# A change to a kernel

A Trainium2 kernel in raw Bass for eight cores. Each change is traced through the code before it is run; then its result is given, and at the end why.

## The inputs

From the reference program:

~~~python
D_MODEL = 1024
BATCH = 4
SEQ = 4096
DEPTH = 1
HEAD_DIM_A = 64
N_HEADS_A = 8
WIDTH_A = N_HEADS_A * HEAD_DIM_A
DILATED_BRANCHES = ((128, 1), (512, 4), (2048, 16))
N_HEADS_B = 8
QK_NOPE_DIM = 64
QK_ROPE_DIM = 32
V_HEAD_DIM = 64
QK_HEAD_DIM_B = QK_NOPE_DIM + QK_ROPE_DIM
Q_LORA_RANK = 768
KV_LORA_RANK = 256
WIDTH_B = N_HEADS_B * V_HEAD_DIM
ROPE_THETA = 10000.0
MIX_WIDTH = WIDTH_A + WIDTH_B
D_FF = 4 * D_MODEL
REL_BUCKETS = 32
REL_MAX_DIST = 2048
Q_BLOCK = 128
EPS = 1e-6
IN_SPLITS = (WIDTH_A, WIDTH_A, WIDTH_A, Q_LORA_RANK, KV_LORA_RANK, QK_ROPE_DIM)
IN_WIDTH = sum(IN_SPLITS)
def setup_inputs(seed: int = 0) -> dict:
    key = jax.random.key(seed)
    ks = jax.random.split(key, 20)
    f32 = jnp.float32
    def nrm(k, shape, fan_in):
        return jax.random.normal(k, shape, f32) * (fan_in ** -0.5)
    def gain(k, n):
        return 1.0 + 0.05 * jax.random.normal(k, (n,), f32)
    x = jax.random.normal(ks[0], (BATCH, SEQ, D_MODEL), f32)
    offset = jax.random.randint(ks[1], (BATCH, 1), 0, 1024, dtype=jnp.int32)
    positions = jnp.arange(SEQ, dtype=jnp.int32)[None, :] + offset
    return {
        "x": x,
        "positions": positions,
        "norm_mix_g": gain(ks[2], D_MODEL),
        "w_in": nrm(ks[3], (D_MODEL, IN_WIDTH), D_MODEL),
        "qnorm_a_g": gain(ks[4], HEAD_DIM_A),
        "knorm_a_g": gain(ks[5], HEAD_DIM_A),
        "rel_bias": 0.5 * jax.random.normal(ks[6], (REL_BUCKETS, N_HEADS_A), f32),
        "cq_norm_g": gain(ks[7], Q_LORA_RANK),
        "ckv_norm_g": gain(ks[8], KV_LORA_RANK),
        "w_uq": nrm(ks[9], (Q_LORA_RANK, N_HEADS_B * QK_HEAD_DIM_B), Q_LORA_RANK),
        "w_ukv": nrm(ks[10], (KV_LORA_RANK, N_HEADS_B * (QK_NOPE_DIM + V_HEAD_DIM)), KV_LORA_RANK),
        "qnorm_b_g": gain(ks[11], QK_HEAD_DIM_B),
        "knorm_b_g": gain(ks[12], QK_HEAD_DIM_B),
        "w_o": nrm(ks[13], (MIX_WIDTH, D_MODEL), MIX_WIDTH),
        "norm_ffn_g": gain(ks[14], D_MODEL),
        "w_ff1": nrm(ks[15], (D_MODEL, D_FF), D_MODEL),
        "w_ff2": nrm(ks[16], (D_FF, D_MODEL), D_FF),
    }
~~~

## The kernel

This version passes the check below. Parts that the changes do not touch are left out, as marked.

~~~python
import math
import contextlib
import numpy as np
import concourse.bass as bass
import concourse.mybir as mybir
from concourse.bass_utils import run_bass_kernel_spmd
F32 = mybir.dt.float32
BF16 = mybir.dt.bfloat16
I32 = mybir.dt.int32
AF = mybir.ActivationFunctionType
ALU = mybir.AluOpType
AXX = mybir.AxisListType.X
S = 4096
D = 1024
NOWN = 2048
EPS = 1e-6
LN = 768
LU = LN + 392
ARENA_BYTES = 212800
PI = math.pi
C1 = 6.28125
C2 = 2.0 * math.pi - 6.28125
G_MIX, G_FFN, G_CQ, G_CKV, G_QA, G_KA, G_QB, G_KB = 0, 8, 16, 22, 24, 25, 26, 27
SCALE_A = 0.125
class Arena:
    def __init__(self, ap, cap):
        self.ap = ap
        self.cap = cap
        self.top = 0
    def alloc(self, nbytes):
        off = (self.top + 63) // 64 * 64
        self.top = off + nbytes
        assert self.top <= self.cap, f"arena overflow {self.top} > {self.cap}"
        return off
    def b16(self, n, parts=128):
        off = self.alloc(2 * n)
        return self.ap[0:parts, off // 2: off // 2 + n]
    def f32(self, n, parts=128, dt=F32):
        off = self.alloc(4 * n)
        return self.ap[0:parts, off // 2: off // 2 + 2 * n].bitcast(dt)
class Queue:
    def __init__(self, e):
        self.e = e
        self.known = {}
    def wait_ge(self, sem, value):
        if value > self.known.get(id(sem), 0):
            self.known[id(sem)] = value
            self.e.wait_ge(sem, value)
def r3(ap, b):
    return ap.rearrange("p (a b) -> p a b", b=b)
class Order:
    def __init__(self):
        self.steps = []
        self.uses = [0] * 8
        self.count = {}
        self.due = []
        self.slot = 0
    def add(self, *step):
        self.steps.append(step)
    def use(self, bank):
        self.uses[bank] += 1
        return self.uses[bank] - 1
    def nth(self, what):
        n = self.count.get(what, 0)
        self.count[what] = n + 1
        return n
    def so_far(self, what):
        return self.count.get(what, 0)
    def ring(self, what, banks):
        b = banks[self.nth(what) % len(banks)]
        return b, self.use(b)
    def later(self, slots, fn):
        self.due.append((self.slot + slots, fn))
    def turn(self):
        self.slot += 1
        while True:
            ready = [d for d in self.due if d[0] <= self.slot]
            if not ready:
                return
            self.due = [d for d in self.due if d[0] > self.slot]
            for _, fn in ready:
                fn()
    def settle(self):
        while self.due:
            self.turn()
    def cut(self):
        self.settle()
        done, self.steps = self.steps, []
        return done
SPA = (0, 1)
SPB = (0, 1, 3)
PB = (0, 1, 2, 3)
TB = (4, 5)
def order_proj(O):
    def norm_and_next(n):
        O.add("xn", n)
        if n + 5 < 32:
            O.add("xl", n + 5)
    def rows(s):
        def x(j):
            O.add("x", 4 * s + j)
            O.later(2, lambda: norm_and_next(4 * s + j))
        def tr(j):
            b, u = O.ring("T", TB)
            O.add("tr", 4 * s + j, b, u)
        return [lambda: x(0), lambda: x(1), lambda: (tr(0), x(2)), lambda: (tr(1), x(3)), lambda: tr(2), lambda: tr(3)]
    def normed(tag, s, t):
        b, u = O.ring("P", PB)
        n = O.nth("sq")
        O.add("pj", tag, s, t, b, u)
        O.add("sq", tag, b, u, n)
        def stats():
            O.add("st", tag, s, t, b, u, n, O.use(6), O.nth("stg"))
        O.later(2, stats)
    def ck(s, j):
        b, u = O.ring("P", PB)
        O.add("ck", s, j, b, u)
        def norm():
            O.add("ckn", s, j, b, u)
            if j == 3:
                O.add("krope", s)
        O.later(2, norm)
    def ctr(s):
        b, u = O.ring("T", TB)
        O.add("ctr", s, b, u)
        b, u = O.ring("T", TB)
        O.add("krt", s, b, u)
    stat_use = {}
    def kb(s, t):
        b, u = O.ring("P", PB)
        n = O.nth("kb")
        O.add("kb", s, t, b, u, n, O.nth("stg"))
        def stats():
            if t == 0:
                stat_use[s] = O.nth("stat")
            O.add("kst", s, t, n, stat_use[s])
        O.later(2, stats)
    def va(s, j):
        b, u = O.ring("P", PB)
        O.add("va", s, j, b, u)
    def vb(s, j):
        b, u = O.ring("P", PB)
        O.add("vb", s, j, b, u)
    def cq(M, t):
        b, u = O.ring("P", PB)
        O.add("cq", M, t, b, u)
    def qb(M, j):
        w = 4 * M + j
        b1, u1 = O.ring("P", PB)
        b2, u2 = O.ring("P", PB)
        O.add("qb", M, j, b1, u1, b2, u2)
        def turn_over():
            b, u = O.ring("T", TB)
            O.add("qtr", M, j, b, u)
        O.later(3, lambda: O.add("qr", w))
        O.later(5, lambda: O.add("qn", w))
        O.later(6, turn_over)
    def kb_stats(s):
        O.add("kstf", s, stat_use[s])
        O.later(2, lambda: O.add("kstl", s, stat_use[s]))
    def cq_stats(M):
        u = O.nth("stat")
        O.add("cqs", M, u)
        O.later(2, lambda: O.add("cql", M, u))
    def table(m):
        b, u = O.ring("P", PB)
        O.add("tt", m // 3, m % 3, b, u)
    def slots(s):
        M = s // 2
        own = s % 2 == 0
        out = [lambda j=j: ck(s, j) for j in range(4)]
        out += [lambda t=t: normed("ka", s, t) for t in range(4)]
        out += [lambda: ctr(s)]
        if own:
            out += [lambda t=t: cq(M, t) for t in range(6)]
        else:
            out += [lambda j=j: va(s, j) for j in range(2)]
        out += [lambda t=t: kb(s, t) for t in range(4)]
        out += [lambda j=j: va(s, j) for j in range(0 if own else 2, 4)]
        out += [lambda: kb_stats(s)]
        if own:
            out += [lambda: cq_stats(M)]
        out += [lambda j=j: vb(s, j) for j in range(4)]
        if own:
            for j in range(4):
                out += [lambda j=j: qb(M, j), lambda j=j: normed("qa", s, j)]
        return out
    for n in range(5):
# ... lines 189 to 193 left out
    for s in range(8):
        main = slots(s)
        side = rows(s + 1) if s < 7 else []
        at = [(k + 1) * len(main) // 7 for k in range(len(side))]
        for k, fn in enumerate(main):
            fn()
            O.turn()
            if s == 7 and k == 14:
                O.add("pre")
            for m, side_fn in enumerate(side):
                if at[m] == k + 1:
                    side_fn()
# ... lines 206 to 208 left out
def block(i, other):
    return 8 * (i // 4) + 4 * other + i % 4
def units_near(M):
    out = []
    for slot, parts in ((3, ((0, 0, 0, 4),)), (2, ((1, 0, 1, 4), (-2, 0, 0, 1))),
                        (1, ((2, 0, 2, 4), (-1, 0, 0, 2))), (7, ((0, 1, 0, 2), (2, 1, 2, 4))),
                        (8, ((1, 1, 1, 3), (3, 1, 3, 4), (-1, 1, 0, 1))), (0, ((3, 0, 3, 4),))):
        parts = [(block(4 * M + i, other), i0, i1) for i, other, i0, i1 in parts if 4 * M + i >= 0]
        out.append((min(v[1] for v in parts), slot, parts))
    return out
FAR = ((0, 16), (1, 80))
def units_b(M):
    out = []
    for i in range(8 * M + 8):
        for other in (0, 1):
            out.append((block(i, other), max(0, i - 8 * M), not other and i >= 8 * M))
    return out
def order_attention(O, tiles, lag):
    groups = []
    for kind, load, M, h, units in tiles:
        f = O.nth("f")
        for k, unit in enumerate(units):
            groups.append((kind, load, M, h, f, unit, k == 0, k == len(units) - 1))
    last_use = {}
# ... lines 233 to 235 left out
    def score(k):
        kind, load, M, h, f, unit, first, last = groups[k]
        if first:
            for what in before.get((kind, load, M), ()):
                if what[0][0] == "l":
                    O.later(6, lambda what=what: O.add(*what))
                else:
                    O.add(*what)
        banks = SPB if kind == "b" else SPA
        p = banks[turns[kind] % len(banks)]
        turns[kind] += 1
        ready = last_use.get(p)
        last_use[p] = ("e", k + 1)
        out_of[k] = p
        O.add("S", kind, k, load, M, h, unit, first, p, ready)
    def value(k):
        kind, load, M, h, f, unit, first, last = groups[k]
        if first:
            p = 2 if kind == "b" else 3 - f % 2
            free_for[f] = (p, last_use.get(p))
            last_use[p] = ("o", f + 1)
        p, ready = free_for[f]
        if kind != "f" or last:
            O.add("PV", kind, k, load, M, h, f, unit, first, last, p, ready)
        if last:
            if kind == "f":
                O.add("of", f, k, p, M)
            else:
                d = O.nth("d")
                O.add("oc", kind, f, k, p, M, d)
                end = k == len(groups) - 1
                O.later(1 if end else 10 if kind == "b" else 5, lambda: O.add("rc", d))
                O.later(3 if end else 18 if kind == "b" else 14, lambda: O.add("fm", kind, d, M, h))
    score(0)
    score(1)
    for k in range(len(groups) + lag):
        if k + 2 < len(groups):
            score(k + 2)
        if k < len(groups):
            kind, load, M, h, f, unit, first, last = groups[k]
            O.add("E", kind, k, h, unit, out_of[k])
            if kind != "b":
                O.add("ma", kind, k, O.nth("ma"), load, unit)
            elif unit[2]:
                O.add("mb", k, O.nth("mb"), unit)
        if k >= lag:
            value(k - lag)
        O.turn()
def bring(tile, *steps):
    before.setdefault(tile, []).extend(steps)
before = {}
for _k, _tile in enumerate([("b", 1, 0), ("b", 1, 0), ("b", 2, 0), ("b", 2, 0), ("b", 3, 0), ("b", 3, 0), ("b", 4, 0)]):
    bring(_tile, ("lp", 0, _k))
for _k, _tile in enumerate([("b", 5, 0), ("b", 5, 0), ("b", 6, 0), ("b", 6, 0), ("b", 7, 0), ("f", 0, 0), ("f", 0, 2)]):
    bring(_tile, ("lp", 1, _k))
for _p in (2, 3):
    for _k, _tile in enumerate([("f", 0), ("f", 0), ("f", 1), ("f", 2), ("f", 3), ("n", 0), ("n", 1)]):
        bring((_tile[0], _p - 1, _tile[1]), ("lp", _p, _k))
for _h in range(4, 8):
    bring(("b", _h - 3, 0), ("lb", _h))
bring(("n", 3, 0), ("lb", 8))
bring(("n", 3, 1), ("lb", 9))
bring(("b", 15, 1), ("lx",))
for _k, _tile in enumerate([("b", 2, 0), ("b", 3, 0), ("b", 6, 0), ("b", 7, 0)]):
    bring(_tile, ("lt", _k))
for _k in range(2):
    bring(("b", 4, 0), ("tn", 0, _k))
    bring(("b", 6, 0), ("tn", 1, _k))
    bring(("f", 1, 1 + 2 * _k), ("tn", 2, _k))
    bring(("f", 2, 1 + 2 * _k), ("tn", 3, _k))
    bring(("b", 5 + _k, 0), ("tp", 0, _k))
    for _p in range(3):
        bring(("n", _p, 1 + _k), ("tp", _p + 1, _k))
for _h in range(8):
    bring(("b", 8 + _h, 1), ("w", _h))
    if 0 < _h < 7:
        bring(("b", 8 + _h, 1), ("lb", 9 + _h))
def order_ffn(O):
    for i in range(16 + 3):
        if i < 16:
            for half in range(2):
                b, u = O.ring("wo", PB)
                O.add("wo", i, half, b, u)
            O.add("hx", i)
        if i >= 3:
            b, u = O.ring("T", TB)
            O.add("htr", i - 3, b, u)
        O.turn()
        if i in (5, 9, 13):
            O.add("w2", i // 4 - 1)
    for g in range(3, 8):
# ... lines 327 to 337 left out
def build_program():
    nc = bass.Bass("TRN2", target_bir_lowering=False)
    def din(name, shape, dt=F32):
        return nc.dram_tensor(name, list(shape), dt, kind="ExternalInput").ap()
    def scratch(name, shape, dt=BF16):
        return nc.dram_tensor(name, list(shape), dt, kind="Internal").ap()
# ... lines 344 to 354 left out
    onesblk_d = din("onesblk", [128, 128])
    oh_d = din("onehot", [32, LU])
    tri_d = din("tri", [128, 128])
    seen_d = din("seen", [128, 32])
    postm_d = din("pos_tm", [128, 32], I32)
    invf_d = din("invf_row", [128, 16])
    out_d = nc.dram_tensor("out", [NOWN, D], F32, kind="ExternalOutput").ap()
    uscr = scratch("uscr", [8, 128, LU])
    ka_d = scratch("ka_d", [4, 128, S])
    qa_d = scratch("qa_d", [4, 128, NOWN])
# ... lines 365 to 372 left out
    O = Order()
# ... lines 374 to 382 left out
    NSTG = 6
    NOSB = 4
    with contextlib.ExitStack() as es:
        arena_t = es.enter_context(nc.sbuf_tensor("arena", [128, ARENA_BYTES // 2], BF16))
        pairT = [es.enter_context(nc.psum_tensor(f"pp{i}", [128, 1024], F32)) for i in range(4)]
        def sem(name):
            return es.enter_context(nc.semaphore(name))
# ... lines 390 to 394 left out
        w_ck, w_ka, w_cq, w_ukv_in, w_va, w_uq_in, w_qa = (sem(n) for n in (
            "w_ck", "w_ka", "w_cq", "w_ukv_in", "w_va", "w_uq_in", "w_qa"))
        rb_in, oh_in, rb_exp, eb_done = sem("rb_in"), sem("oh_in"), sem("rb_exp"), sem("eb_done")
        ust_out, tt_dve, tt_act = [sem(f"ust_out{i}") for i in range(2)], sem("tt_dve"), sem("tt_act")
        prep, trig_done, tab_done = sem("prep"), sem("trig_done"), sem("tab_done")
        x_in = [sem(f"x_in{i}") for i in range(5)]
        x_ss, x_ln, x_rs, xs_done = sem("x_ss"), sem("x_ln"), sem("x_rs"), sem("xs_done")
        sq_done, rs_done = sem("sq_done"), sem("rs_done")
        stg_out = [sem(f"stg_out{i}") for i in range(NSTG)]
        ck_ss, ck_ln, ck_rs, kr_raw = sem("ck_ss"), sem("ck_ln"), sem("ck_rs"), sem("kr_raw")
        kr_tmp, kr_rot, krs_out = sem("kr_tmp"), sem("kr_rot"), sem("krs_out")
        stat_free = sem("stat_free")
        kb_sq, kst_done, ssk_ln, rk_done = sem("kb_sq"), sem("kst_done"), sem("ssk_ln"), sem("rk_done")
        va_out = [sem(f"va_out{i}") for i in range(2)]
        vb_out = [sem(f"vb_out{i}") for i in range(2)]
        va_one, vb_one = sem("va_one"), sem("vb_one")
        cq_sq, cqs_done, rq_ln, rq_done = sem("cq_sq"), sem("cqs_done"), sem("rq_ln"), sem("rq_done")
        q_sq, q_tmp, q_rope, q_red, q_ln, q_rs, q_n, qb_out = (sem(n) for n in (
            "q_sq", "q_tmp", "q_rope", "q_red", "q_ln", "q_rs", "q_n", "qb_out"))
        lb_in = [sem(f"lb_in{i}") for i in range(4)]
        lc_in = [sem(f"lc_in{i}") for i in range(2)]
        la_in = [sem(f"la_in{i}") for i in range(2)]
        lv_in = [sem(f"lv_in{i}") for i in range(2)]
        lt_in = [sem(f"lt_in{i}") for i in range(2)]
        lk_in = [sem(f"lk_in{i}") for i in range(2)]
        tp_done, tn_tmp, tn_done = sem("tp_done"), sem("tn_tmp"), sem("tn_done")
        s_full, e_done, ma_done, mb_done, pv_done = sem("s_full"), sem("e_done"), sem("ma_done"), sem("mb_done"), sem("pv_done")
        oc_done, den_in, rc_done, rd_out, fm_done = sem("oc_done"), [sem(f"den_in{i}") for i in range(2)], sem("rc_done"), sem("rd_out"), sem("fm_done")
        rb_bc = [sem(f"rb_bc{i}") for i in range(2)]
        w1_in = [sem(f"w1_in{g}") for g in range(8)]
        w2_in = [sem(f"w2_in{g}") for g in range(8)]
        wo_in = sem("wo_in")
        hx_in = [sem(f"hx_in{i}") for i in range(6)]
        hs_out = [sem(f"hs_out{i}") for i in range(6)]
        h_ss, h_ln, h_rs, hs_done = sem("h_ss"), sem("h_ln"), sem("h_rs"), sem("hs_done")
        hid_done = sem("hid_done")
        ho_in = [sem(f"ho_in{i}") for i in range(2)]
        o_out = [sem(f"o_out{i}") for i in range(2)]
        A = Arena(arena_t, ARENA_BYTES)
        ident, onesblk, tri = A.b16(128), A.b16(128), A.b16(128)
        gcols = A.f32(32)
        ones1 = A.b16(1)
        MIX_BYTES, KV_BYTES, W1_BYTES = 32768, 28800, 81920
        gkn, seen = A.f32(1), A.f32(32)
        rkB3 = r3(A.f32(256), 8)
        small = A.f32(16)
        base = (A.top + 63) // 64 * 64
# ... lines 442 to 489 left out
        relb, eb = st.f32(8, parts=32), st.b16(8 * 128, parts=32)
        ust = [st.b16(LU) for _ in range(2)]
        oh = st.b16(LU, parts=32)
        st.top = trig_at
        ang, nf, tt_ = st.f32(512), st.f32(512), st.f32(512)
# ... lines 495 to 503 left out
        KV = []
        for i in range(2):
            KV.append(dict(K=A.b16(S, parts=96), Q=A.b16(1024, parts=96),
                           V=r3(A.b16(32 * 65), 65)))
# ... lines 508 to 514 left out
        KVh = [dict(K=KV[i % 2]["K"][:, 2048 * (i // 2):2048 * (i // 2 + 1)], V=KV[i % 2]["V"][:, 16 * (i // 2):16 * (i // 2 + 1), :],
                    Q=KV[i]["Q"] if i < 2 else Qx[i - 2]) for i in range(4)]
# ... lines 517 to 526 left out
        PA = []
        A.top = kv_end
        for i in range(2):
            PA.append(dict(K=A.b16(S), Q=A.b16(NOWN), V=r3(A.b16(32 * 130), 130),
                           VF=A.b16(2 * 16 * 130).rearrange("p (t r d) -> p t r d", t=2, r=16, d=130),
                           nr3=r3(A.b16(2 * 640), 640), fr3=r3(A.b16(2 * 384), 384),
                           TT3=r3(A.b16(2 * 12 * 128), 12 * 128), TF4=A.b16(2 * 2 * 128).rearrange("p (t h c) -> p t h c", t=2, h=2)))
        assert A.top <= w1_end
# ... lines 535 to 550 left out
        def pe_p(q, e):
            for t in plan_p:
                k = t[0]
                if k == "tt":
                    _, h, n, b, u = t
                    w = min(512, LU - n * 512)
                    q.wait_ge(oh_in, 16)
                    q.wait_ge(eb_done, 1)
# ... lines 559 to 579 left out
                elif k == "pj":
# ... lines 581 to 585 left out
                    W = Wka3 if tag == "ka" else Wqa3
# ... lines 587 to 685 left out
        def pair_ready(q, ready):
            if ready:
                q.wait_ge(e_done if ready[0] == "e" else oc_done, ready[1])
        def head_buf(load):
            return KVh[load % 4] if load < 8 else KV[load % 2]
        def pe_a(q, e):
# ... lines 692 to 694 left out
            for t in plan_a:
                k = t[0]
                if k == "S":
# ... lines 698 to 708 left out
                    if kind == "n":
                        P = PA[load % 2]
                        for n, i0, i1 in unit[2]:
                            for hd in range(2):
                                rows = slice(hd * 64, hd * 64 + 64)
                                mm = e.matmul(pairs[p][:, hd * 512 + i0 * 128:hd * 512 + i1 * 128],
                                              lhsT=P["K"][rows, n * 128:(n + 1) * 128],
                                              rhs=P["Q"][rows, M * 512 + i0 * 128:M * 512 + i1 * 128], start=True, stop=True)
                    elif kind == "f":
                        P = PA[load % 2]
                        half, c0 = unit
                        for j in range(4):
                            for hd in range(2):
                                rows = slice(hd * 64, hd * 64 + 64)
                                res = slice((4 * M + j) * 8, (4 * M + j) * 8 + 8)
                                mm = e.matmul(pairs[p][:, hd * 512 + j * 128 + c0:hd * 512 + (j + 1) * 128],
                                              lhsT=KF3[rows, 4 * M + j, half * 128:(half + 1) * 128],
                                              rhs=r3(P["Q"], 128)[rows, c0 // 8:16, res], start=True, stop=True)
                    else:
                        n, i0, _ = unit
                        P = head_buf(load)
# ... lines 730 to 733 left out
                elif k == "PV":
# ... lines 735 to 738 left out
                    if kind == "n":
                        q.wait_ge(ma_done, mask_of[g] + 1)
                        q.wait_ge(lv_in[load % 2], 32 * (load // 2 + 1))
                        for n, i0, i1 in unit[2]:
                            for hd in range(2):
                                mm = e.matmul(ot[0:65, hd * 512 + i0 * 128:hd * 512 + i1 * 128],
                                              lhsT=PA[load % 2]["V"][:, n, hd * 65:(hd + 1) * 65],
                                              rhs=pb3[g % 6][:, hd, i0 * 128:i1 * 128], start=first, stop=last)
                        mm.then_inc(pv_done, 1)
                    elif kind == "f":
                        q.wait_ge(ma_done, mask_of[g] + 1)
                        for j in range(4):
                            for half, c0 in FAR:
                                for hd in range(2):
                                    mm = e.matmul(ot[0:65, hd * 512 + j * 128 + c0:hd * 512 + (j + 1) * 128],
                                                  lhsT=PA[load % 2]["VF"][:, half, 4 * M + j, hd * 65:(hd + 1) * 65],
                                                  rhs=pb3[(g - 1 + half) % 6][:, hd, j * 128 + c0:(j + 1) * 128],
                                                  start=half == 0, stop=half == 1)
                        mm.then_inc(pv_done, 2)
# ... lines 758 to 770 left out
        def w2_rows(f):
            return W2a3[:, f, :] if f < 8 else W2b3[:, f - 8, :] if f < 24 else W2c3[:, f - 24, :]
# ... lines 773 to 815 left out
        def act_p(q, e):
            for t in plan_p:
                k = t[0]
                if k == "tab":
                    for n, dst in enumerate((sin_tm, cos_tm)):
                        q.wait_ge(prep, prep_end[n])
                        e.activation(out=dst, in_=rrs[n], func=AF.Sin).then_inc(trig_done, 1)
# ... lines 823 to 965 left out
        def dve_trig(q, e):
            at = [0]
            def done(i):
                i.then_inc(prep, 1)
                at[0] += 1
                q.wait_ge(prep, at[0])
                return at[0]
            q.wait_ge(con_sp, 80)
            done(e.tensor_copy(out=ptf, in_=pti))
            done(e.tensor_tensor(out=r3(ang, 16), in0=ptf.unsqueeze(2).to_broadcast([128, 32, 16]),
                                 in1=invf_row.unsqueeze(1).to_broadcast([128, 32, 16]), op=ALU.mult))
            for n, shift in enumerate((0.0, PI / 2)):
                rr = rrs[n]
                done(e.tensor_scalar(out=posi, in0=ang, scalar1=1.0 / (2 * PI), scalar2=0.5 + shift / (2 * PI),
# ... lines 980 to 1009 left out
        def dve_p(q, e):
            e.memset(ones1, 1.0).then_inc(con_ms, 1)
            dve_trig(q, e)
            for t in plan_p:
# ... lines 1014 to 1016 left out
                elif k == "tt" and t[2] != 1:
                    _, h, n, b, u = t
                    w = min(512, LU - n * 512)
                    q.wait_ge(full[b], u + 1)
                    if h >= 2:
# ... lines 1022 to 1040 left out
                elif k == "va":
                    _, s, j, b, u = t
                    q.wait_ge(full[b], u + 1)
                    if s >= 2:
                        q.wait_ge(va_out[s % 2], VA_OUT * (s // 2))
                    dst = VaS[s % 2][:, :, j, :].rearrange("p a (h d) -> p a h d", d=65)[:, :, :, 0:64]
                    e.tensor_copy(out=dst, in_=ps[b].rearrange("p (a h d) -> p a h d", h=2, d=64)).then_inc(free[b], 1)
# ... lines 1048 to 1111 left out
        def dve_a(q, e):
            q.wait_ge(qb_out, 64)
            for t in plan_a:
                k = t[0]
                if k == "ma":
                    _, kind, g, m, load, unit = t
                    P = PA[load % 2]
                    q.wait_ge(e_done, g + 1)
                    q.wait_ge(tn_done, 2 * load + 2)
                    if kind == "n":
                        i0, slot, _ = unit
                        pv = pb3[g % 6][:, :, i0 * 128:512]
                        e.tensor_tensor(out=pv, in0=pv, in1=P["TT3"][:, :, (slot + i0) * 128:(slot + 4) * 128],
                                        op=ALU.mult).then_inc(ma_done, 1)
                    else:
                        half, c0 = unit
                        p0 = pb3[g % 6][:, 0, c0:128]
                        pv = bass.AP(p0.tensor, p0.offset, [list(p0.ap[0]), [512, 2], [128, 4], [1, 128 - c0]])
                        t0 = P["TF4"][:, half, 0, c0:128]
                        tv = bass.AP(t0.tensor, t0.offset, [list(t0.ap[0]), [128, 2], [0, 4], [1, 128 - c0]])
                        e.tensor_tensor(out=pv, in0=pv, in1=tv, op=ALU.mult).then_inc(ma_done, 1)
                elif k == "tn":
                    _, pair, hd = t
                    P = PA[pair % 2]
                    if pair >= 2:
                        q.wait_ge(ma_done, pair_ma[pair - 2])
                    else:
                        stage_1_over(q)
                    q.wait_ge(lt_in[pair % 2], LT_NEED * (pair // 2 + 1))
                    for half in range(2):
                        f0 = r3(P["fr3"][:, hd, 256 * half:256 + 128 * half], 16)[:, :, 0:8]
                        e.tensor_copy(out=r3(P["TF4"][:, half, hd, 64 * half:128], 8), in_=f0)
                    near = P["nr3"][:, hd, :].rearrange("p (d a r) -> p d r a", a=8, r=16)
                    T = P["TT3"][:, hd, :]
                    n0 = 2 * (2 * pair + hd)
                    for slot, d0, n in ((0, 0, 3), (7, 1, 2)):
                        e.tensor_copy(out=T[:, slot * 128:(slot + n) * 128].rearrange("p (d r a) -> p d r a", r=16, a=8),
                                      in_=near[:, d0:d0 + 2 * n - 1:2]).then_inc(tn_tmp, 1)
                    e.memset(T[:, 768:896], 0.0)
                    q.wait_ge(tn_tmp, n0 + 2)
                    e.tensor_copy(out=T[:, 384:768], in_=T[:, 0:384])
                    e.tensor_copy(out=T[:, 1408:1536], in_=T[:, 896:1024])
                    e.tensor_copy(out=T[:, 1152:1408], in_=T[:, 896:1152]).then_inc(tn_done, 1)
                elif k == "mb":
                    _, g, m, unit = t
                    i0 = unit[1]
                    pv = pb3[g % 6].rearrange("p a b -> p (a b)")[:, i0 * 128:(i0 + 1) * 128]
                    q.wait_ge(e_done, g + 1)
                    e.tensor_tensor(out=pv, in0=pv, in1=tri, op=ALU.mult).then_inc(mb_done, 1)
                elif k == "of":
                    _, f, g, p, rt = t
                    q.wait_ge(pv_done, g + 1)
# ... lines 1164 to 1167 left out
                elif k == "oc":
# ... lines 1169 to 1175 left out
                    else:
                        q.wait_ge(oc_done, f)
                        i0 = 0 if M else 2
                        if not M:
                            e.tensor_copy(out=r3(osb[d % NOSB], 512)[:, :, 0:256], in_=r3(pairs[p][0:65, :], 512)[:, :, 0:256])
                        for hd in range(2):
                            cols = slice(hd * 512 + i0 * 128, hd * 512 + 512)
                            far = Ofar3[:, hd, :].rearrange("p (r i a) -> p i r a", r=16, a=8)[:, 4 * M + i0:4 * M + 4]
                            add = e.tensor_tensor(out=osb[d % NOSB][:, cols].rearrange("p (i r a) -> p i r a", r=16, a=8),
                                                  in0=pairs[p][0:65, cols].rearrange("p (i r a) -> p i r a", r=16, a=8),
                                                  in1=far, op=ALU.add)
                        add.then_inc(oc_done, 1)
                elif k == "rc":
                    d = t[1]
                    q.wait_ge(den_in[d % 2], 16 * (d // 2 + 1))
# ... lines 1191 to 1230 left out
        def gp_p(q, e):
# ... lines 1232 to 1234 left out
            def w_cols(W3, c0, c1, done):
                e.dma_start(out=W3, in_=w_in[:, c0:c1].rearrange("(k p) c -> p k c", p=128)).then_inc(done, 16)
# ... lines 1237 to 1247 left out
            for t in plan_p:
# ... lines 1249 to 1254 left out
                elif k == "krope":
                    s = t[1]
                    n0 = 4 * s
                    q.wait_ge(tab_done, 23)
                    q.wait_ge(kr_raw, n0 + 4)
                    if s:
                        q.wait_ge(full[krt_use[s - 1][0]], krt_use[s - 1][1] + 1)
                        q.wait_ge(kr_rot, s)
                    e.tensor_tensor(out=krm3, in0=krw3, in1=CAk3[:, n0:n0 + 4, :], op=ALU.mult).then_inc(kr_tmp, 1)
                    e.tensor_tensor(out=krt3[:, :, 0:16], in0=krw3[:, :, 16:32], in1=SBk3[:, n0:n0 + 4, 0:16],
                                    op=ALU.mult).then_inc(kr_tmp, 1)
                    e.tensor_tensor(out=krt3[:, :, 16:32], in0=krw3[:, :, 0:16], in1=SBk3[:, n0:n0 + 4, 16:32],
                                    op=ALU.mult).then_inc(kr_tmp, 1)
                    q.wait_ge(kr_tmp, 3 * s + 3)
                    e.tensor_tensor(out=krr3, in0=krm3, in1=krt3, op=ALU.add).then_inc(kr_rot, 1)
                elif k == "va" and t[2] == 0:
                    s = t[1]
                    if s >= 2:
                        q.wait_ge(va_out[s % 2], VA_OUT * (s // 2))
                    one = VaS[s % 2].rearrange("p a n (h d) -> p a n h d", d=65)[:, :, :, :, 64]
                    e.tensor_copy(out=one, in_=seen[:, 4 * s:4 * s + 4].unsqueeze(1).unsqueeze(3).to_broadcast([128, 4, 4, 2])).then_inc(va_one, 1)
# ... lines 1276 to 1303 left out
        def gp_finish(q, e, t):
            _, kind, d, M, h = t
            q.wait_ge(rb_bc[d % 2], 16 * (d // 2 + 1))
            for half in range(2):
                hc = slice(half * 512, (half + 1) * 512)
                if kind == "n":
                    dst = mixA3[half * 64:half * 64 + 64, h, M * 512:(M + 1) * 512]
                else:
                    dst = mixB3[(h % 2) * 64:(h % 2) * 64 + 64, h // 2, M * 1024 + half * 512:M * 1024 + (half + 1) * 512]
                q.wait_ge(fm_done, 2 * d + half)
                e.tensor_tensor(out=dst, in0=osb[d % NOSB][0:64, hc], in1=rbc[d % 2][:, hc], op=ALU.mult).then_inc(fm_done, 1)
        def gp_tables(q, e, pair, part):
            P = PA[pair % 2]
            q.wait_ge(lk_in[pair % 2], 32 * (pair // 2 + 1))
            if pair:
                q.wait_ge(s_full, far_end[pair - 1] + 1)
            for b0 in (16 * part, 16 * part + 8):
                kf = e.tensor_copy(out=r3(KF3.rearrange("p r c -> p (r c)"), 8).rearrange("p (r b) a -> p b r a", b=32)[:, b0:b0 + 8],
                                   in_=P["K"].rearrange("p (b r a) -> p b r a", r=16, a=8)[:, b0:b0 + 8])
            kf.then_inc(tp_done, 1)
        def gp_a(q, e):
            pieces = finished = 0
            stage_1_over(q)
            for t in plan_a:
                if t[0] == "fm":
                    q.wait_ge(tp_done, pieces)
                    if t[2] == n_div - 1:
# ... lines 1331 to 1373 left out
        def stage_1_over(q):
            for b in range(7):
                q.wait_ge(full[b], uses_p[b])
                q.wait_ge(free[b], uses_p[b])
            q.wait_ge(stat_free, uses_stat)
            q.wait_ge(rk_done, 8)
            q.wait_ge(xs_done, 32)
            for i in range(NSTG):
                q.wait_ge(stg_out[i], 16 * len(range(i, n_stg, NSTG)))
            for i in range(2):
                q.wait_ge(va_out[i], 4 * VA_OUT)
                q.wait_ge(vb_out[i], 64)
                q.wait_ge(ust_out[i], 64)
            q.wait_ge(krs_out, 128)
            q.wait_ge(qb_out, 64)
        def load_piece(q, e, pair, piece):
            P, i = PA[pair % 2], pair % 2
            if piece < 2:
                cols = slice(2048 * piece, 2048 * piece + 2048)
                e.dma_start(out=P["K"][:, cols], in_=ka_d[pair][:, cols]).then_inc(lk_in[i], 16)
            elif piece == 2:
                e.dma_start(out=P["Q"], in_=qa_d[pair]).then_inc(la_in[i], 16)
            elif piece < 5:
                half = piece - 3
                e.dma_start(out=P["VF"][:, half].rearrange("p r d -> p (r d)"),
                            in_=vf_d[pair][128 * half:128 * half + 128, :]).then_inc(la_in[i], 16)
            else:
                nb = slice(16 * (piece - 5), 16 * (piece - 4))
                e.dma_start(out=P["V"][:, nb, :], in_=va_d[pair][:, nb, :]).then_inc(lv_in[i], 16)
        def load_tables(q, e, pair):
            P, d = PA[pair % 2], lt_in[pair % 2]
            for hd in range(2):
                u0 = (2 * pair + hd) * 128 * LU
                e.dma_start(out=P["nr3"][:, hd, :],
                            in_=bass.AP(uscr.tensor, u0 + 127, [[8 * LU - 1, 16], [LU - 16, 8], [1, 640]])).then_inc(d, 16)
                for c in range(8):
                    half, n0 = c // 4, 32 * (c % 4)
                    y0 = 128 + 128 * half - 64 * (c // 2) + 8 * (c % 2)
                    w = 128 if half else 256
                    e.dma_start(out=P["fr3"][n0:n0 + 32, hd, 256 * half:256 * half + w],
                                in_=bass.AP(uscr.tensor, u0 + n0 * LU + LN + y0,
                                            [[8 * LU - 16, 4], [LU - 1, 8], [1, w]])).then_inc(d, 16)
        def load_head(q, e, load):
            M, h = load // 8, load % 8
            d, P = (lc_in[load % 2] if M else lb_in[load % 4]), head_buf(load)
            nb = 16 * (M + 1)
            r0 = (h % 2) * 64
            e.dma_start(out=P["Q"], in_=qb_d[h][:, M * 1024:(M + 1) * 1024]).then_inc(d, 16)
            e.dma_start(out=P["K"][0:64, 0:nb * 128], in_=kb_d[h // 2][r0:r0 + 64, 0:nb * 128]).then_inc(d, 16)
            e.dma_start(out=P["K"][64:96, 0:nb * 128], in_=kr_d[:, 0:nb * 128]).then_inc(d, 16)
            e.dma_start(out=P["V"][:, 0:nb, :], in_=vb_d[h][:, 0:nb, :]).then_inc(d, 16)
        def sp_p(q, e):
            e.dma_start(out=relb, in_=relb_d).then_inc(rb_in, 16)
            for dst, src in ((pti, postm_d), (invf_row, invf_d), (gcols, gcols_d), (grow, grow_d)):
                e.dma_start(out=dst, in_=src).then_inc(con_sp, 16)
            e.dma_start(out=seen, in_=seen_d).then_inc(con_sp, 16)
            for t in plan_p:
                k = t[0]
                if k == "xl":
                    n = t[1]
                    q.wait_ge(xs_done, n - 4)
                    e.dma_start(out=xbuf[n % 5], in_=xr[n * 128:(n + 1) * 128, :]).then_inc(x_in[n % 5], 16)
                elif k == "tt" and t[2] == 2:
                    _, h, n, b, u = t
                    for bb, uu in tt_use[h]:
                        q.wait_ge(free[bb], uu + 1)
                    e.dma_start(out=uscr[h], in_=ust[h % 2]).then_inc(ust_out[h % 2], 16)
                elif k == "st":
                    _, tag, s, ft, b, u, n, u6, sn = t
# ... lines 1443 to 1453 left out
                elif k == "va":
# ... lines 1455 to 1457 left out
                    for pair in range(4):
                        dst = bass.AP(vf_d.tensor, (pair * 32 + 4 * s + j) * 128 * 130, [[130, 16], [16 * 130, 8], [1, 130]])
                        e.dma_start(out=dst, in_=VaS[s % 2][:, pair, j, :]).then_inc(va_out[s % 2], 16)
                    if j == 3:
# ... lines 1462 to 1469 left out
                    _, M, j, b, u = t
                    for bb, uu in qtr_use[M]:
                        q.wait_ge(free[bb], uu + 1)
                    e.dma_start(out=qb_d[:, :, M * 512:(M + 1) * 512].rearrange("h p c -> p h c"), in_=QbS3).then_inc(qb_out, 16)
                elif k == "pre":
                    q.wait_ge(full[qb_end[3][0]], qb_end[3][1] + 1)
                    q.wait_ge(full[x_end[6][0]], x_end[6][1] + 1)
                    for i in range(NSTG):
                        q.wait_ge(stg_out[i], 16 * len(range(i, half_stg, NSTG)))
                    q.wait_ge(krs_out, 64)
                    for i in range(2):
                        q.wait_ge(vb_out[i], 32)
                    q.wait_ge(qb_out, 64)
                    for load in range(4):
                        load_head(q, e, load)
        def sp_a(q, e):
            for t in plan_a:
                k = t[0]
                if k == "lb":
                    load = t[1]
                    q.wait_ge(pv_done, head_end[load - 4 if load < 8 else load - 2] + 1)
                    load_head(q, e, load)
                elif k == "lt":
                    pair = t[1]
                    stage_1_over(q)
                    if pair >= 2:
                        q.wait_ge(tn_done, 2 * (pair - 1))
                    load_tables(q, e, pair)
                elif k == "oc":
                    _, kind, f, g, p, M, d = t
                    q.wait_ge(oc_done, f + 1)
                    q.wait_ge(rc_done, d - 1)
                    e.dma_start(out=den[d % 2], in_=osb[d % NOSB][64:65, :]).then_inc(den_in[d % 2], 16)
                elif k == "rc":
                    d = t[1]
                    q.wait_ge(rc_done, d + 1)
                    e.dma_start(out=rd_d[d].rearrange("(p c) -> p c", c=8), in_=rcp[d % 2]).then_inc(rd_out, 16)
                    q.wait_ge(rd_out, 16 * (d + 1))
                    q.wait_ge(fm_done, 2 * (d - 1))
                    e.dma_start(out=rbc[d % 2], in_=bass.AP(rd_d.tensor, d * 1024, [[0, 64], [1, 1024]])).then_inc(rb_bc[d % 2], 16)
                else:
                    sp_c(q, e, t)
            for j in range(2):
                q.wait_ge(o_out[j], 128)
        def sp_c(q, e, t):
            k = t[0]
            if k in ("lx", "hx"):
                i = t[1] if k == "hx" else None
                for v in range(6) if k == "lx" else (i + 4,):
                    if (v < 6) == (k == "lx") and v < 16:
                        if v < 6:
                            q.wait_ge(oc_done, far_out)
                            q.wait_ge(s_full, far_end[3] + 1)
                        else:
                            q.wait_ge(hs_out[v % 6], 16 * (v // 6))
                            q.wait_ge(hs_done, v - 5)
                        row = (v // 4) * 1024 + (v % 4) * 128
                        e.dma_start(out=wt[v % 6], in_=xr[row:row + 128, :]).then_inc(hx_in[v % 6], 16)
                if k == "lx":
                    return
                q.wait_ge(free[wo_bank[i, 0][0]], wo_bank[i, 0][1] + 1)
# ... lines 1531 to 1554 left out
        st_bank = {t[6]: t[4:6] for t in every if t[0] == "st"}
        x_end = {}
        for t in plan_p:
            if t[0] in ("pj", "va"):
                x_end[t[1 if t[0] == "va" else 2]] = t[-2:]
        ck_bank = {t[1:3]: t[3:5] for t in every if t[0] == "ck"}
        ctr_use = {t[1]: t[2:4] for t in every if t[0] == "ctr"}
        krt_use = {t[1]: t[2:4] for t in every if t[0] == "krt"}
        vb_end = {t[1]: t[3:5] for t in every if t[0] == "vb"}
        qb_end = {t[1]: t[5:7] for t in every if t[0] == "qb"}
        qtr_bank = {4 * t[1] + t[2]: t[3:5] for t in every if t[0] == "qtr"}
        tt_use, va_use, vb_use, qtr_use = {}, {}, {}, {}
        for t in plan_p:
            if t[0] in ("tt", "va", "vb", "qtr"):
                {"tt": tt_use, "va": va_use, "vb": vb_use, "qtr": qtr_use}[t[0]].setdefault(t[1], []).append(t[3:5])
        pair_end = {t[3]: t[2] for t in plan_a if t[0] == "PV" and t[1] == "n"}
        head_end = {t[3]: t[2] for t in plan_a if t[0] == "PV" and t[1] == "b"}
        mask_of = {t[1]: t[2] for t in plan_a if t[0] == "mb"}
        mask_of.update({t[2]: t[3] for t in plan_a if t[0] == "ma"})
        lo_last = [8 * ((8 * M + 3) // 4) + 4 + 3 for M in range(2)]
        half_stg = 1 + max(t[-1] for t in plan_p if t[0] == "kb" and t[1] == 3)
        far_end = {t[3]: t[2] for t in plan_a if t[0] == "S" and t[1] == "f"}
        pair_ma = {t[4]: t[3] + 1 for t in plan_a if t[0] == "ma"}
        LT_NEED, VA_OUT = 16 * 2 * 9, 16 * 17
        n_stg = O.so_far("stg")
        n_groups = sum(t[0] == "E" for t in plan_a)
        n_out, n_div = O.so_far("f"), O.so_far("d")
        last_fm = plan_a.index([t for t in plan_a if t[0] == "fm"][-1])
        rows_ahead = sum(t[0] == "hx" for t in plan_a[:last_fm])
        far_out = max(t[2] for t in plan_a if t[0] == "oc" and t[1] == "n") + 1
        wo_bank = {t[1:3]: t[3:5] for t in plan_a if t[0] == "wo"}
        htr_bank = {t[1]: t[2:4] for t in plan_a if t[0] == "htr"}
        dn_bank = {t[1:4]: t[4:6] for t in plan_a if t[0] == "dn"}
        def halves(i0):
            return [(i0, 4), (4, 8)] if i0 < 4 else [(i0, 8)]
        def program(e, *stages):
            q = Queue(e)
            for stage in stages:
                stage(q, e)
        with nc.Block() as block:
            @block.tensor
            def _(e):
                program(e, pe_p, pe_a)
            @block.scalar
            def _(e):
                program(e, act_p, act_a)
            @block.vector
            def _(e):
                program(e, dve_p, dve_a)
            @block.gpsimd
            def _(e):
                program(e, gp_p, gp_a)
            @block.sync
            def _(e):
                program(e, sp_p, sp_a)
    return nc
def t5_bucket(dist):
    dist = np.asarray(dist, dtype=np.int64)
    max_exact = 16
    safe = np.maximum(dist, 1).astype(np.float32)
    large = max_exact + (np.log(safe / max_exact) / math.log(2048 / max_exact) * (32 - max_exact)).astype(np.int64)
    large = np.minimum(large, 31)
    return np.where(dist < max_exact, dist, large).astype(np.int32)
TAU = np.array([16 * (n % 8) + n // 8 for n in range(128)])
def static_consts():
    o = np.arange(513)
    mult = ((o <= 128).astype(np.float32) + (o % 4 == 0).astype(np.float32) + (o % 16 == 0).astype(np.float32))
    oh = np.zeros((32, LU), np.float32)
    oh[t5_bucket(o), o + 127] = mult
    m = np.arange(33, 129)
    oh[t5_bucket(16 * m), LN + 128 + m] = 1.0
    tri = (TAU[None, :] >= TAU[:, None]).astype(np.float32)
    return oh, tri
def block_order(p):
    out = []
    for M in range(4):
        out += [2 * i + p for i in range(4 * M, 4 * M + 4)]
        out += [2 * i if p else 2 * i - 1 for i in range(4 * M, 4 * M + 4)]
    return out
def make_in_maps(inp):
# ... lines 1635 to 1642 left out
    gcols[:, 24] = np.tile(np.asarray(inp["qnorm_a_g"], f32), 2)
    gcols[:, 25] = np.tile(np.asarray(inp["knorm_a_g"], f32), 2)
    gcols[:, 26] = np.tile(np.asarray(inp["qnorm_b_g"], f32)[0:64], 2)
    gcols[:, 27] = np.tile(np.asarray(inp["knorm_b_g"], f32)[0:64], 2)
# ... lines 1647 to 1652 left out
    shared = dict(
# ... lines 1654 to 1656 left out
        gcols=gcols, grow=np.ascontiguousarray(np.tile(grow[None, :], (128, 1))),
        rel_bias=np.ascontiguousarray(inp["rel_bias"], f32), ident=np.eye(128, dtype=f32), onesblk=onesblk,
        onehot=oh, tri=tri, invf_row=np.ascontiguousarray(np.tile(inv_freq[None, :], (128, 1))))
    maps = []
    for c in range(8):
# ... lines 1662 to 1666 left out
        m.update(xr=np.concatenate([zx if k < 0 else xb[k] for k in order]),
                 pos_tm=np.ascontiguousarray(np.stack([zp if k < 0 else pb[k] for k in order], axis=1)),
                 seen=np.ascontiguousarray(np.tile(np.array([k >= 0 for k in order], f32)[None, :], (128, 1))))
        maps.append(m)
    return maps
_CACHE = {}
# ... lines 1673 to 1687 left out
~~~

## The check

Each version is built for the chip and then run in the instruction-level simulator with its race detector on. The run must end, and the outputs must be finite and agree with the reference within bounds. A version can fail by a data race, a semaphore race, a deadlock, NaN or inf, wrong values, a read of memory that it has not written, or a refusal by the build. The simulator fills memory that was never written with NaN and refuses most reads of bytes that still belong to an earlier tile.

## Change 1, to the kernel above

~~~diff
--- before.py
+++ after.py
@@ -264,8 +264,9 @@
                 d = O.nth("d")
                 O.add("oc", kind, f, k, p, M, d)
                 end = k == len(groups) - 1
-                O.later(1 if end else 10 if kind == "b" else 5, lambda: O.add("rc", d))
-                O.later(3 if end else 18 if kind == "b" else 14, lambda: O.add("fm", kind, d, M, h))
+                O.later(1 if end else 16 if kind == "b" else 9, lambda: O.add("rc", d))
+                O.later(2 if end else 20 if kind == "b" else 11, lambda: O.add("rb", d))
+                O.later(3 if end else 26 if kind == "b" else 18, lambda: O.add("fm", kind, d, M, h))
     score(0)
     score(1)
     for k in range(len(groups) + lag):
@@ -296,11 +297,11 @@
 bring(("n", 3, 0), ("lb", 8))
 bring(("n", 3, 1), ("lb", 9))
 bring(("b", 15, 1), ("lx",))
-for _k, _tile in enumerate([("b", 2, 0), ("b", 3, 0), ("b", 6, 0), ("b", 7, 0)]):
-    bring(_tile, ("lt", _k))
+for _k, _tile in enumerate([("b", 1, 0), ("b", 2, 0), ("b", 3, 0), ("b", 4, 0), ("b", 5, 0), ("b", 6, 0), ("b", 7, 0), ("f", 0, 0)]):
+    bring(_tile, ("lt", _k // 2, _k % 2))
 for _k in range(2):
-    bring(("b", 4, 0), ("tn", 0, _k))
-    bring(("b", 6, 0), ("tn", 1, _k))
+    bring(("b", 3 + _k, 0), ("tn", 0, _k))
+    bring(("b", 5 + _k, 0), ("tn", 1, _k))
     bring(("f", 1, 1 + 2 * _k), ("tn", 2, _k))
     bring(("f", 2, 1 + 2 * _k), ("tn", 3, _k))
     bring(("b", 5 + _k, 0), ("tp", 0, _k))
@@ -1137,7 +1138,7 @@
                         q.wait_ge(ma_done, pair_ma[pair - 2])
                     else:
                         stage_1_over(q)
-                    q.wait_ge(lt_in[pair % 2], LT_NEED * (pair // 2 + 1))
+                    q.wait_ge(lt_in[pair % 2], LT_NEED * (2 * (pair // 2) + hd + 1))
                     for half in range(2):
                         f0 = r3(P["fr3"][:, hd, 256 * half:256 + 128 * half], 16)[:, :, 0:8]
                         e.tensor_copy(out=r3(P["TF4"][:, half, hd, 64 * half:128], 8), in_=f0)
@@ -1400,19 +1401,18 @@
             else:
                 nb = slice(16 * (piece - 5), 16 * (piece - 4))
                 e.dma_start(out=P["V"][:, nb, :], in_=va_d[pair][:, nb, :]).then_inc(lv_in[i], 16)
-        def load_tables(q, e, pair):
+        def load_table(q, e, pair, hd):
             P, d = PA[pair % 2], lt_in[pair % 2]
-            for hd in range(2):
-                u0 = (2 * pair + hd) * 128 * LU
-                e.dma_start(out=P["nr3"][:, hd, :],
-                            in_=bass.AP(uscr.tensor, u0 + 127, [[8 * LU - 1, 16], [LU - 16, 8], [1, 640]])).then_inc(d, 16)
-                for c in range(8):
-                    half, n0 = c // 4, 32 * (c % 4)
-                    y0 = 128 + 128 * half - 64 * (c // 2) + 8 * (c % 2)
-                    w = 128 if half else 256
-                    e.dma_start(out=P["fr3"][n0:n0 + 32, hd, 256 * half:256 * half + w],
-                                in_=bass.AP(uscr.tensor, u0 + n0 * LU + LN + y0,
-                                            [[8 * LU - 16, 4], [LU - 1, 8], [1, w]])).then_inc(d, 16)
+            u0 = (2 * pair + hd) * 128 * LU
+            e.dma_start(out=P["nr3"][:, hd, :],
+                        in_=bass.AP(uscr.tensor, u0 + 127, [[8 * LU - 1, 16], [LU - 16, 8], [1, 640]])).then_inc(d, 16)
+            for c in range(8):
+                half, n0 = c // 4, 32 * (c % 4)
+                y0 = 128 + 128 * half - 64 * (c // 2) + 8 * (c % 2)
+                w = 128 if half else 256
+                e.dma_start(out=P["fr3"][n0:n0 + 32, hd, 256 * half:256 * half + w],
+                            in_=bass.AP(uscr.tensor, u0 + n0 * LU + LN + y0,
+                                        [[8 * LU - 16, 4], [LU - 1, 8], [1, w]])).then_inc(d, 16)
         def load_head(q, e, load):
             M, h = load // 8, load % 8
             d, P = (lc_in[load % 2] if M else lb_in[load % 4]), head_buf(load)
@@ -1490,11 +1490,11 @@
                     q.wait_ge(pv_done, head_end[load - 4 if load < 8 else load - 2] + 1)
                     load_head(q, e, load)
                 elif k == "lt":
-                    pair = t[1]
+                    _, pair, hd = t
                     stage_1_over(q)
                     if pair >= 2:
                         q.wait_ge(tn_done, 2 * (pair - 1))
-                    load_tables(q, e, pair)
+                    load_table(q, e, pair, hd)
                 elif k == "oc":
                     _, kind, f, g, p, M, d = t
                     q.wait_ge(oc_done, f + 1)
@@ -1504,6 +1504,8 @@
                     d = t[1]
                     q.wait_ge(rc_done, d + 1)
                     e.dma_start(out=rd_d[d].rearrange("(p c) -> p c", c=8), in_=rcp[d % 2]).then_inc(rd_out, 16)
+                elif k == "rb":
+                    d = t[1]
                     q.wait_ge(rd_out, 16 * (d + 1))
                     q.wait_ge(fm_done, 2 * (d - 1))
                     e.dma_start(out=rbc[d % 2], in_=bass.AP(rd_d.tensor, d * 1024, [[0, 64], [1, 1024]])).then_inc(rb_bc[d % 2], 16)
@@ -1575,7 +1577,7 @@
         half_stg = 1 + max(t[-1] for t in plan_p if t[0] == "kb" and t[1] == 3)
         far_end = {t[3]: t[2] for t in plan_a if t[0] == "S" and t[1] == "f"}
         pair_ma = {t[4]: t[3] + 1 for t in plan_a if t[0] == "ma"}
-        LT_NEED, VA_OUT = 16 * 2 * 9, 16 * 17
+        LT_NEED, VA_OUT = 16 * 9, 16 * 17
         n_stg = O.so_far("stg")
         n_groups = sum(t[0] == "E" for t in plan_a)
         n_out, n_div = O.so_far("f"), O.so_far("d")
~~~

### Trace

1. The hunks, in order.
 - order_attention: the delay of "rc" changes (10 to 16 for kind b, 5 to 9 for n), "rb" is a new step, and "fm" moves to 26/18. This touches den, rcp, rd_d, rbc, osb and the semaphores den_in, rc_done, rd_out, rb_bc, fm_done.
 - bring list: four "lt" steps become eight, each with a head index. "tn" for pairs 0 and 1 is spread over two tiles each.
 - dve_a "tn": the threshold on lt_in[pair % 2] becomes per head.
 - load_tables becomes load_table, with one head per call (nr3 and fr3 of that head).
 - sp_a "lt": unpacks pair and hd.
 - sp_a "rc"/"rb": the rd_out wait, the fm_done wait and the rbc load move into "rb".
 - LT_NEED: 288 becomes 144.

2. Delays for kind b at M = 0. `units_b(0)` gives 8 × 2 = 16 units, so "oc" of d at slot s is followed by "oc" of d+1 at s+16. "rc" of d is due at s+16 and is emitted by the `O.turn()` that ends iteration s+15, just before "oc" of d+1. On SP, "oc" of d+1 executes `q.wait_ge(rc_done, d + 1 - 1)`, which needs only the rc of d−1. Then "rb" d comes at s+20 and "fm" d at s+26, while the next "rc" comes at s+32. The order per d is therefore oc, rc, rb, fm. No cycle appears here.

3. Delays for kind n. A near tile has 6 units and a far tile 2. If they alternate, "oc" steps are 8 slots apart. Then rc is at s+9, rb at s+11, the next rc at s+17 and fm at s+18. The "oc" of d+2 at s+16 waits `rc_done` ≥ d+1, met by the rc of d at s+9. "rb" d waits fm_done ≥ 2(d−1), which is the fm of d−2, emitted at s−16+18 = s+2. If near tiles follow each other at 6 slots, that fm is at s+6 and still precedes. The true tile list is in lines left out.

4. From the last b tile to a near tile: can steps swap? Take oc d (b) at s and oc d+1 (n) at s+8. The rc steps fall at s+16 and s+17, then rb d+1 at s+19 and rb d at s+20. SP would wait rd_out ≥ 16(d+2) first. Both stores are already issued by then, so the full count means both landed, and rb d's smaller wait is already known to `Queue`. rb d+1 also waits fm_done ≥ 2d, the fm of d−1 at s+10. The fm steps both fall at s+26, d first because its entry was registered first. The swap does no harm. The final tile uses 1, 2 and 3 slots, in the right order.

5. Does the moved rbc load lose a guard? `rb` keeps both `q.wait_ge(rd_out, 16 * (d + 1))` and `q.wait_ge(fm_done, 2 * (d - 1))` in front of the load. The DVE code for "rc" past den_in is left out, so the guard on rcp reuse cannot be read there. osb has four buffers against a delay of 26 slots; its guard in "oc" is also left out.

6. The new load schedule. The list gives lt(0,0) at tile b1, lt(0,1) at b2, lt(1,0) at b3, lt(1,1) at b4, lt(2,0) at b5, lt(2,1) at b6, lt(3,0) at b7 and lt(3,1) at f(0,0). Each is delayed by 6 slots by the "l" branch in score. tn(0,0) is at b3 and tn(0,1) at b4; tn(1,0) is at b5 and tn(1,1) at b6. A b tile has 16 groups, so lt(0,1), six slots into b2's load point, precedes tn(0,0) by about ten slots in plan order.

7. Buffer reuse by pairs 2 and 3. lt(2,0) waits `tn_done` ≥ 2(2−1) = 2, both heads of pair 0, given at b4, before b5. lt(3,0) and lt(3,1) wait tn_done ≥ 4, given at b6. No overwrite of nr3 or fr3 before their reads, and no cycle: those tn steps depend only on earlier loads.

8. Indices. `load_table` writes nr3[:, hd, :] once and fr3 in eight pieces: 9 DMAs, 9 × 16 = 144 = LT_NEED. The values for lt_in[0] are: pair 0 hd 0 waits 144, hd 1 waits 288; pair 2 hd 0 waits 144·3 = 432, hd 1 waits 576. lt_in[1] has the same series for pairs 1 and 3. The totals agree with the 36 DMAs on each semaphore, so no wait is starved.

9. Is a wait of 144 met only by head 0's nine DMAs? SP issues lt(0,0), incrementing lt_in[0], and later lt(0,1), incrementing the same lt_in[0]. Lines on SP between them: "oc" waits oc_done and rc_done, "rc" waits rc_done, and "lt" waits stage 1's semaphores. None names lt_in. The first printed wait on lt_in is `q.wait_ge(lt_in[pair % 2], LT_NEED * (2 * (pair // 2) + hd + 1))` on DVE at tn(0,0), and lt(0,1) does not wait for that either: its tn_done wait exists only for `pair >= 2`. So 18 DMAs, worth 288, can be in flight against a threshold of 144.

10. Does issue order on SP save it? The Trainium skill's page on DMA bandwidth and descriptors says completion is not FIFO per issuing engine, and that when DMAs in flight share a semaphore, early completions of a later one can fill the count of an earlier one; it calls for one semaphore per in-flight slot. Here some of head 1's increments can raise lt_in[0] to 144 while one of head 0's pieces is still missing. The fr3 pieces of 32 partitions and the nr3 load of 128 rows differ in shape, so they need not finish in order. Time makes the mix unlikely, since lt(0,1) is issued a tile later, but no instruction orders it.

11. Compare the former wait. 288 was the full sum of pair 0's 18 DMAs, and pair 2's loads came only after tn_done ≥ 2, which follows that wait. Every increment outstanding was needed. The new 288 at tn(0,1) is still a full sum; the new 144 is not. The pattern repeats at tn(1,0) with lt(1,1) issued at b4 before b5, at 432 for pair 2 (lt(2,0) at b5, lt(2,1) at b6, tn(2,0) only at f(1,1)), and for pair 3.

12. Consequence at the reader. After the 144 wait, tn(0,0) copies P["fr3"][:, 0, ...] to TF4 and nr3[:, 0, :] to TT3. Those reads have no other order with the loads, so the unordered bytes follow from the ambiguous wait; the root is the semaphore.

13. Weighing. The rc/rb/fm rearrangement closes on counts, and the table counts add up. What remains is the threshold of 144 on a semaphore that head 1's DMAs also increment before the wait is passed, at four places and in every schedule of the plan. The forecast is a semaphore race first met at tn(0,0); a data race on fr3 or nr3 is the second reading of the same fault.

Verdict before the run: it fails with a semaphore race (chance of passing: 9 in 100).

### Result

The version failed with a semaphore race.

~~~text
SemaphoreRace: DVE (I-13023) waits for semaphore $194 lt_in0 >= 144, which can be met by SP (I-15528) (incremented it to 16), SP (I-15529) (incremented it to 32), SP (I-15530) (incremented it to 48), SP (I-15531) (incremented it to 64), SP (I-15532) (incremented it to 80), SP (I-15533) (incremented it to 96), SP (I-15534) (incremented it to 112), SP (I-15535) (incremented it to 128), SP (I-15536) (incremented it to 144) and also by SP (I-15536) (incremented it to 144), SP (I-15546) (incremented it to 160), SP (I-15547) (incremented it to 176), SP (I-15548) (incremented it to 192), SP (I-15549) (incremented it to 208), SP (I-15550) (incremented it to 224), SP (I-15551) (incremented it to 240), SP (I-15552) (incremented it to 256), SP (I-15553) (incremented it to 272): on hardware the wait may pass after either.
~~~

## Trying a fix

Steps 9 to 11 found it: I-13023 is tn(0,0)'s wait for 144 on lt_in0; I-15528 to I-15536 are lt(0,0), and I-15546 to I-15553 belong to lt(0,1). The wait must demand the pair's full 288. The rd_out stores that would overlap under the spacing step 4 assumed get an order too.

~~~diff
--- before.py
+++ after.py
@@ -1139,5 +1139,5 @@
                     else:
                         stage_1_over(q)
-                    q.wait_ge(lt_in[pair % 2], LT_NEED * (2 * (pair // 2) + hd + 1))
+                    q.wait_ge(lt_in[pair % 2], 2 * LT_NEED * (pair // 2 + 1))
                     for half in range(2):
                         f0 = r3(P["fr3"][:, hd, 256 * half:256 + 128 * half], 16)[:, :, 0:8]
@@ -1504,4 +1504,5 @@
                     d = t[1]
                     q.wait_ge(rc_done, d + 1)
+                    q.wait_ge(rd_out, 16 * d)
                     e.dma_start(out=rd_d[d].rearrange("(p c) -> p c", c=8), in_=rcp[d % 2]).then_inc(rd_out, 16)
                 elif k == "rb":
~~~

Waits of 288 and 576 need all 18 or 36 DMAs, and the next pair on that semaphore loads only after tn_done. Both heads' loads precede the first tn in plan order, so nothing starves, and no semaphore is added. The rd_out wait asks only for stores already issued. The left-out tile list and DVE guards on rcp and osb remain the risk for the new delays. Chance of passing: 85 in 100.

The patched version passed the check.

The pass confirms the whole-pair sum for `lt_in`; the patched version was not run on a chip. That cures the fault with more order than needed: `tn` of head 0 again awaits head 1's loads, giving up the per-head wait, while the split loads stay. "The wait must demand" is too strong: a semaphore per head would also serve. No message named `rd_out`, and no run tested its hunk alone, so it remains a precaution.

## Why change 1 failed

The deciding rule is in the Trainium skill's DMA page: DMAs in flight on one semaphore can fill a count before an earlier one has landed, so a threshold proves a load only when every increment on that semaphore that it does not count is ordered after the wait or after the increments that it counts. Before the change these lines were protected by the whole-pair sum and by the `tn_done` wait ahead of the next pair's loads. A chip could read unlanded `nr3` or `fr3` bytes; how often is not shown.

The trace in hindsight. Steps 9 to 11 decided it. Step 9's list of SP steps between the two loads is incomplete: the `lb` step brought at b2, with its wait on `pv_done`, also stands there; it does not name `lt_in` either, so the conclusion holds. The numbers of steps 8 and 11 hold on recount, 432 for pair 2's head 0 included. The data race on `fr3` or `nr3` that step 13 gives as a second reading would be a consequence of the same wait; the message does not report it, and the patched version showed none. Steps 3 and 5 rested on left-out lines, and so did the spacing of 8 slots that step 4 assumed, on which the overlap of the `rd_out` stores depends; the pass settles the rc/rb/fm reordering only for the simulator.

To carry over. When one batch of DMA loads on a semaphore is split into parts waited for separately, check whether a later part's DMAs are ordered after the earlier part's wait, or after the completion of the earlier part's DMAs; if neither holds, a partial count on the shared semaphore does not prove that the earlier part has landed.
